# A change to a kernel

A Trainium2 kernel in raw Bass. Each change is traced through the code before it is run; then its result is given, and at the end why.

## The inputs

From the reference program:

~~~python
D_MODEL = 1024
BATCH = 1
SEQ = 2048
DEPTH = 1
CHUNK = 64
MIX_WIDTH = D_MODEL
ATTN_WIDTH = MIX_WIDTH // 2
HEAD_DIM = 64
N_Q_HEADS = ATTN_WIDTH // HEAD_DIM
N_KV_HEADS = 2
GQA_GROUP = N_Q_HEADS // N_KV_HEADS
WINDOW = 128
WINDOW_CHUNKS = WINDOW // CHUNK
ROPE_DIM = HEAD_DIM // 4
ROPE_THETA = 500000.0
HGRN_WIDTH = MIX_WIDTH - ATTN_WIDTH
HGRN_EXPAND = 128
HGRN_HEADS = HGRN_WIDTH // HGRN_EXPAND
HGRN_DK = HGRN_EXPAND
HGRN_DV = HGRN_WIDTH // HGRN_HEADS
D_FF = -(-8 * D_MODEL // (3 * 256)) * 256
RMS_EPS = 1e-6
NEG_INF = -1e30
Q_A = N_Q_HEADS * HEAD_DIM
KV_A = N_KV_HEADS * HEAD_DIM
IN_WIDTH = Q_A + 2 * KV_A + 4 * HGRN_WIDTH
SPLIT_POINTS = (Q_A, Q_A + KV_A, Q_A + 2 * KV_A, Q_A + 2 * KV_A + HGRN_WIDTH, Q_A + 2 * KV_A + 2 * HGRN_WIDTH, Q_A + 2 * KV_A + 3 * HGRN_WIDTH)
kernel_name = 'hymba_swa_sink_hgrn2_block'
_drawn_inputs = setup_inputs
def setup_inputs(seed: int = 0) -> dict:
    key = jax.random.key(seed)
    ks = jax.random.split(key, 12)
    def nrm(k, shape, scale):
        return jax.random.normal(k, shape, jnp.float32) * scale
    return {
        'x': nrm(ks[0], (BATCH, SEQ, D_MODEL), 1.0),
        'w_in': nrm(ks[1], (DEPTH, D_MODEL, IN_WIDTH), D_MODEL ** -0.5),
        'w_out': nrm(ks[2], (DEPTH, MIX_WIDTH, D_MODEL), MIX_WIDTH ** -0.5),
        'norm1_w': 1.0 + nrm(ks[3], (DEPTH, D_MODEL), 0.02),
        'norm2_w': 1.0 + nrm(ks[4], (DEPTH, D_MODEL), 0.02),
        'q_norm_w': 1.0 + nrm(ks[5], (DEPTH, HEAD_DIM), 0.02),
        'k_norm_w': 1.0 + nrm(ks[6], (DEPTH, HEAD_DIM), 0.02),
        'attn_sinks': nrm(ks[7], (DEPTH, N_Q_HEADS), 0.5),
        'hgrn_lb_logits': nrm(ks[8], (DEPTH + 1, HGRN_WIDTH), 0.5),
        'hgrn_gnorm_w': 1.0 + nrm(ks[9], (DEPTH, HGRN_DV), 0.02),
        'w_gate_up': nrm(ks[10], (DEPTH, D_MODEL, 2 * D_FF), D_MODEL ** -0.5),
        'w_down': nrm(ks[11], (DEPTH, D_FF, D_MODEL), D_FF ** -0.5),
    }
def setup_inputs(seed=0):
    import zlib
    import numpy as np
    out = dict(_drawn_inputs(seed))
    spreads = {}
    factors = {'norm1_w': 4.594,
     'norm2_w': 12.67,
     'q_norm_w': 8.0,
     'k_norm_w': 8.0,
     'attn_sinks': 8.0,
     'hgrn_gnorm_w': 5.866}
    for name, (base, spread) in spreads.items():
        noise = np.random.default_rng([zlib.crc32(name.encode()), seed]).standard_normal(out[name].shape)
        drawn = base * np.exp(spread * noise) if base else spread * noise
        out[name] = __import__('jax').numpy.asarray(drawn.astype(out[name].dtype))
    for name, factor in factors.items():
        out[name] = (out[name] * factor).astype(out[name].dtype)
    return out
~~~

## The kernel

This version passes the check below. Parts that the changes do not touch are left out, as marked.

~~~python
from contextlib import ExitStack
import numpy as np
import concourse.bass as bass
from concourse import mybir
F32 = mybir.dt.float32
F32R = mybir.dt.float32r
BF16 = mybir.dt.bfloat16
U32 = mybir.dt.uint32
ALU = mybir.AluOpType
ACT = mybir.ActivationFunctionType
AX = mybir.AxisListType
P = 128
SEQ, D = 2048, 1024
KT = D // P
CHUNK = 64
HD = 64
N_Q, N_KV = 8, 2
SLOTS = N_Q + N_KV
ROPE = HD // 4
HG = 4
D_FF = 2816
FT = D_FF // P
EPS = 1e-6
NEG = -1e30
TB = 512
NB = SEQ // TB
TT = TB // P
NC = TB // CHUNK
WC = 256
TH = 1024
HT = TH // P
CHUNKS = [("KV", 512, 256), ("QA0", 0, 256), ("QA1", 256, 256), ("F0", 1280, 128), ("F1", 1408, 128),
          ("Q01", 768, 256), ("I01", 1792, 256), ("G01", 2304, 256), ("F23", 1536, 256), ("Q23", 1024, 256),
          ("I23", 2048, 256), ("G23", 2560, 256)]
NW = len(CHUNKS) + D // WC
FIRST_HEAD = {"F0": 0, "F1": 1, "F23": 2, "Q01": 0, "Q23": 2}
HALF_CHUNKS = [n for n, c in enumerate(CHUNKS) if c[2] < WC]
WHOLE_CHUNKS = [n for n in range(NW) if n not in HALF_CHUNKS]
def chunk_name(n):
    return CHUNKS[n][0] if n < len(CHUNKS) else f"WO{n - len(CHUNKS)}"
def chunk_groups(n):
    name = chunk_name(n)
    return CHUNKS[n][2] // P if name in FIRST_HEAD else TT
GROUPS_TO = [sum(chunk_groups(m) for m in range(n)) for n in range(NW + 1)]
N_GROUPS = GROUPS_TO[NW]
CHUNK_AT = {chunk_name(n): n for n in range(NW)}
def block_steps():
    at = {}
    def after(name, group, *steps):
        at.setdefault((name, group), []).extend(steps)
# ... lines 51 to 110 left out
STEPS = block_steps()
def of_next_block(step):
    return step[0] in ("sq", "n1a", "n1b", "xT") or step[0] in ("split_hi", "split_lo") and step[1] == NW
def left_out(step, b):
    return of_next_block(step) if b == NB - 1 else step[0] == "mix"
LAST_YT_AT = 3
TR_KINDS = ("qT", "pt", "kt", "ds", "yt", "xT")
TR_USES = [s for s in STEPS if s[0] in TR_KINDS]
assert len(TR_USES) % 2 == 0
class Signal:
    def __init__(self, nc, ctx, name, per_pass, ahead=0):
        self.sem = ctx.enter_context(nc.semaphore(name))
        self.per_pass, self.ahead = per_pass, ahead
    def upto(self, n_pass, k):
        return n_pass * self.per_pass + (k + self.ahead)
class Places:
    def __init__(self, nc, at=0):
        self.nc, self.at = nc, at or (nc.sbuf_base + 63) // 64 * 64
    def put(self, name, shape, dt, at=None):
        size = int(np.prod(shape[1:])) * (2 if dt == BF16 else 4)
        offset = self.at if at is None else at
        if at is None:
            self.at += (size + 31) // 32 * 32
            assert self.at <= self.nc.sbuf_usable_end, (name, self.at)
        return self.nc.alloc_sbuf_tensor_at(name, list(shape), dt, offset=offset)
class Kept:
    def __init__(self, nc, ctx):
# ... lines 138 to 140 left out
        self.w_stage, self.stage_at = [], []
# ... lines 142 to 148 left out
        self.gu_loaded, self.first_hx_loaded = ctx.enter_context(nc.semaphore("gu_loaded0")), ctx.enter_context(nc.semaphore("first_hx_loaded"))
# ... lines 150 to 163 left out
def store_mixed(eng, hc, half, p, x, t, mixed, before, stored):
    to = hc[half].rearrange("b r q c -> r q b c")[:, p]
    eng.wait_ge(mixed, before + 1)
    eng.dma_start(to[:, 0:2], x[:, 0, :].rearrange("r (b c) -> r b c", b=2)).then_inc(stored, 16)
    eng.wait_ge(mixed, before + 2)
    eng.dma_start(to[:, 2:4], x[:, 1, :].rearrange("r (b c) -> r b c", b=2)).then_inc(stored, 16)
    eng.wait_ge(mixed, before + 3)
    eng.dma_start(to[:, 4:7], t[:]).then_inc(stored, 16)
def three_passes(pe, out, stationary, moving, tiles=range(KT), before=None, adds=False, ends=KT - 1):
    for k in tiles:
        if before is not None:
            before(k)
        pe.matmul(out, stationary[0](k), moving[0](k), start=(k == 0 and not adds), stop=False, skip_group_check=adds)
        pe.matmul(out, stationary[0](k), moving[1](k), start=False, stop=False, skip_group_check=adds)
        last = pe.matmul(out, stationary[1](k), moving[0](k), start=False, stop=(k == ends), skip_group_check=adds)
    return last
def build_phase_a(nc, ctx, dram, x_mid, hc, kept):
    def sem(name):
        return ctx.enter_context(nc.semaphore(name))
    def signal(name, per_pass, ahead=0):
        return Signal(nc, ctx, name, per_pass, ahead)
    ident, mid_ms = kept.ident, kept.mid_ms
    mem = Places(nc, kept.end)
    put = mem.put
# ... lines 188 to 261 left out
    def bank(name):
        return ctx.enter_context(nc.psum_tensor(name, [P, 512], F32))
# ... lines 264 to 338 left out
        kind = chunk_name(n)[:2] if chunk_name(n)[:2] in ("KV", "QA", "WO") else chunk_name(n)[0]
# ... lines 340 to 347 left out
        def load(n):
            m = n % NW
            if m in HALF_CHUNKS:
                sp.dma_start(w_stage[n % 2][:, :, 0:P], dram["w_half"][HALF_CHUNKS.index(m)]).then_inc(w_loaded[n % 2], 16)
            else:
                sp.dma_start(w_stage[n % 2][:, :, :], dram["w_whole"][WHOLE_CHUNKS.index(m)]).then_inc(w_loaded[n % 2], 16)
        first = dram["x_pad"][0].rearrange("(t p) d -> p t d", p=P)
# ... lines 355 to 361 left out
        def load_mix(p):
            if p > 0:
                sp.wait_ge(hc_stored, 48 * p)
            sp.dma_start(mix_x[:], mid_pairs[0, p]).then_inc(mix_in, 16)
# ... lines 366 to 388 left out
        def wait(sem, value):
            pool.wait_ge(sem, value)
            pool.sem_inc(pool_waited, 1)
        def load_rope(b):
            pool.dma_start(rope[:], dram["rope"][b:b + 1].rearrange("o p t c -> p (o t) c")).then_inc(rope_loaded, 16)
        def load_block(b):
            pool.dma_start(x_in[:], dram["x_pad"][b:b + 1].rearrange("o (t p) d -> p (o t) d", p=P)).then_inc(x_loaded, 16)
            load_rope(b)
# ... lines 397 to 406 left out
        def power(out, in_, width, ready, done, value, shape=None):
            pool.drain()
            pool.wait_ge(ready.sem, value)
            pool.tensor_tensor(out, in_, neg_half[:, 0:width], ALU.pow).then_inc(done.sem, 1)
# ... lines 411 to 417 left out
            def load_res(c, b=b):
                pool.dma_start(x_res[c % 2][:], x_cols[b:b + 1, :, :, c, :].rearrange("o p t n -> p (o t) n")).then_inc(xr_loaded[c % 2], 16)
            def store_res(c, b=b):
                wait(mid_squared.sem, mid_squared.upto(b, TT * (c + 1)))
                pool.dma_start(mid_cols[b:b + 1, :, :, c, :].rearrange("o p t n -> p (o t) n"), x_res[c % 2][:]).then_inc(xr_stored[c % 2], 16)
# ... lines 423 to 464 left out
        def split(b, n):
            s = n % 2
            loaded = b * (16 * NW // 2) + 16 * ((n + 1) // 2 + (1 - s))
            act.wait_ge(w_loaded[s], loaded)
            if n >= 1:
                act.wait_ge(pj_full.sem, pj_full.upto(b, GROUPS_TO[max(n - 1, 0)]))
            cols = P if n % NW in HALF_CHUNKS else WC
            act.activation(w_hi[s][:, :, 0:cols], w_stage[s][:, :, 0:cols], ACT.Copy).then_inc(w_hi_ready.sem, 1)
        def square_x(b, t):
            act.drain()
            if t == 0:
                act.wait_ge(x_loaded, b * 16 + 16)
            last = act.activation(junk[:], x_in[:, t, :], ACT.Square, accum_out=ss[:, t:t + 1])
            if t == TT - 1:
                last.then_inc(ss_ready.sem, 1)
        def evacuate_x(b, k, use, bank):
            act.wait_ge(tr_full.sem, tr_full.upto(b, use + 1))
            act.activation(hT_hi[:, k, :], bank[:], ACT.Copy, scale=n1w[:, k:k + 1]).then_inc(h_hi_ready.sem, 1)
# ... lines 483 to 495 left out
            def use_exp_table():
                if table[0] != "exp":
                    act.preload_act_table_set("natural_log_exp_and_others")
                table[0] = "exp"
# ... lines 500 to 611 left out
        def transpose_x(b, k, use, bank):
            if k == 0:
                pe.wait_ge(xn_ready.sem, xn_ready.upto(b, 1))
            for t in range(TT):
                last = pe.transpose(bank[:, t * P:(t + 1) * P], x_in[:, t, k * P:(k + 1) * P], ident[:])
            last.then_inc(tr_full.sem, 1)
        def bank_read(b, use):
            if use >= 2:
                read, index = tr_read[TR_USES[use - 2][0]]
                pe.wait_ge(read.sem, read.upto(b, index(TR_USES[use - 2])))
        def transpose_y(b, h, use):
            pe.wait_ge(y_nat_ready.sem, y_nat_ready.upto(b, h + 1))
            bank_read(b, use)
            for t in range(TT):
                last = pe.transpose(tr[use % 2][:, t * P:(t + 1) * P], y_nat[:, t, :], ident[:])
            last.then_inc(tr_full.sem, 1)
# ... lines 628 to 775 left out
    def _(dve):
        def split(b, n):
            s = n % 2
            cols = P if n % NW in HALF_CHUNKS else WC
            dve.wait_ge(w_hi_ready.sem, w_hi_ready.upto(b, n))
            dve.tensor_tensor(w_lo[s][:, :, 0:cols], w_stage[s][:, :, 0:cols], w_hi[s][:, :, 0:cols].bitcast(F32), ALU.subtract).then_inc(w_lo_ready.sem, 1)
        def mean_square_x(b):
            dve.wait_ge(ss_ready.sem, ss_ready.upto(b, 1))
            dve.tensor_scalar(ss[:], ss[:], 1.0 / D, EPS, ALU.mult, ALU.add).then_inc(ms_ready.sem, 1)
        def scale_x(b, t):
            if t == 0:
                dve.wait_ge(x_rs_ready.sem, x_rs_ready.upto(b, 1))
            last = dve.tensor_scalar(x_in[:, t, :], x_in[:, t, :], x_rs[:, t:t + 1], None, ALU.mult)
            if t == TT - 1:
                last.then_inc(xn_ready.sem, 1)
        def low_part(out, ps, weight, hi, ready):
            dve.scalar_tensor_tensor(out=out, in0=ps, scalar=weight, in1=hi.bitcast(F32), op0=ALU.mult, op1=ALU.subtract).then_inc(ready.sem, 1)
        def evacuate_x(b, k, bank):
            dve.wait_ge(h_hi_ready.sem, h_hi_ready.upto(b, k + 1))
            low_part(hT_lo[:, k, :], bank[:], n1w[:, k:k + 1], hT_hi[:, k, :], hT_ready)
# ... lines 796 to 822 left out
        for b in range(NB):
            use = 0
            for step in STEPS:
# ... lines 826 to 830 left out
                elif kind == "proj" and chunk_name(step[1])[:2] == "WO":
# ... lines 832 to 835 left out
                    dve.wait_ge(pj_full.sem, pj_full.upto(b, GROUPS_TO[n] + g + 1))
                    dve.tensor_tensor(x_res[c % 2][:, g, :], x_res[c % 2][:, g, :], pj[(GROUPS_TO[n] + g) % 2][:, 0:WC], ALU.add).then_inc(res_done.sem, 1)
                elif kind == "qn1":
                    t = step[1]
                    dve.wait_ge(q_sq_ready.sem, q_sq_ready.upto(b, t + 1))
                    dve.tensor_reduce(q_ss[:, t, :], qk_sq[:], AX.X, ALU.add)
                    dve.drain()
                    dve.tensor_scalar(q_ss[:, t, :], q_ss[:, t, :], 1.0 / HD, EPS, ALU.mult, ALU.add).then_inc(q_ms_ready.sem, 1)
                elif kind == "qn2":
                    t = step[1]
# ... lines 846 to 862 left out
                    dve.drain()
                    dve.tensor_tensor(q[:, :, 0:ROPE], rope_u[:], rope_v[:], ALU.add).then_inc(qk_ready.sem, 1)
                elif kind == "ha":
                    h = step[1]
                    dve.wait_ge(f_ready.sem, f_ready.upto(b, h + 1))
                    dve.tensor_scalar(f_gate[h][:], f_gate[h][:], one_less_lb[:, h:h + 1], lb[:, h:h + 1], ALU.mult, ALU.add).then_inc(fg_ready.sem, 1)
                elif kind == "hb":
                    h, s = step[1], step[1] % 2
# ... lines 871 to 879 left out
                    dve.tensor_tensor(k_end[s][:].rearrange("p (c s) -> p c s", s=CHUNK),
                                      chunks[:, :, CHUNK - 1:CHUNK].broadcast_to([P, NC, CHUNK]), chunks, ALU.subtract).then_inc(b_ready.sem, 1)
                elif kind == "hc":
                    h, s = step[1], step[1] % 2
# ... lines 884 to 889 left out
                elif kind == "sm1":
# ... lines 891 to 900 left out
                    dve.tensor_scalar(neg_top[:, s, :], top[:, s, :], -1.0, None, ALU.mult)
                    dve.tensor_tensor(sink_less[:, s, :], sink[:, kv, :], top[:, s, :], ALU.subtract).then_inc(sink_less_ready.sem, 1)
                elif kind == "sm2":
                    u, s = step[1], step[1] % 2
# ... lines 905 to 908 left out
                    dve.drain()
                    dve.tensor_tensor(prob[s][:], prob[s][:], denom[:, s, :, None].broadcast_to([P, 4, P]), ALU.mult).then_inc(prob_ready.sem, 1)
                elif kind == "pv":
                    t = step[1]
                    dve.wait_ge(yA_hi_ready.sem, yA_hi_ready.upto(b, t + 1))
                    split_cols = "p j (c q) -> p j c q"
                    dve.tensor_tensor(yA_lo[:, :, t * P:(t + 1) * P].rearrange(split_cols, c=2),
                                      pvb[:].rearrange("p (c j q) -> p j c q", c=2, j=4),
                                      yA_hi[:, :, t * P:(t + 1) * P].rearrange(split_cols, c=2).bitcast(F32), ALU.subtract).then_inc(yA_ready.sem, 1)
                elif kind == "att":
                    h = step[1]
# ... lines 920 to 932 left out
                elif kind == "on1":
                    h = step[1]
                    dve.wait_ge(o_sq_ready.sem, o_sq_ready.upto(b, h + 1))
                    dve.tensor_scalar(o_ss[:], o_ss[:], 1.0 / P, EPS, ALU.mult, ALU.add).then_inc(o_ms_ready.sem, 1)
                elif kind == "on2":
                    h = step[1]
                    dve.wait_ge(o_rs_ready.sem, o_rs_ready.upto(b, h + 1))
                    dve.tensor_tensor(y_nat[:], hb[:].rearrange("p (t c) -> p t c", c=P), o_rs[:, :, None].broadcast_to([P, TT, P]), ALU.mult).then_inc(hb_read.sem, 1)
                elif kind == "on3":
                    h = step[1]
# ... lines 943 to 967 left out
            dve.drain()
            dve.tensor_scalar(mid_ms[:, b * TT:(b + 1) * TT], mid_sum[:], 1.0 / D, EPS, ALU.mult, ALU.add).then_inc(mid_ready.sem, 1)
PRODUCTS = ("P1", "P6", "P5", "P2", "P7", "P3", "P4")
RIGHT = ("B11", "T2", "T1", "B21", "T3", "B22", "T4")
HC = ("B11", "B21", "T3", "B22", "T1", "T2", "T4")
LEFT = {"P1": (1, 0), "P6": (1, 1), "P5": (1, 2), "P2": (2, 0), "P7": (2, 2), "P3": (2, 3), "P4": (2, 1)}
BANK = {"P1": "A", "P6": "B", "P5": "C", "P2": "A", "P7": "B", "P3": "C", "P4": "D"}
ADDS = ("P2", "P7", "P3")
UNITS = 2 * FT
NP = len(PRODUCTS)
PAIRS = 4
K2 = KT // 2
TURNS = {(0, i): (0, i + 2) for i in range(5)}
TURNS.update({(FT - 1, i): (1, i - 1) for i in range(1, 7)})
TURNS[(FT, 0)] = (1, 6)
MIX_AT = (4, 7, 10, 13)
PAIRS_FF = FT // 2
TILES = 8
STAGES = ("P1", "P6", "P7", "P2", "P5", "P3", "P4")
A_SUMS = ("A11", "S2", "S3", "A12", "S1", "S4", "A22")
W_BLOCKS = ("B22", "B12", "B11", "B21")
W_SPAN = {"P1": (2, 1), "P6": (0, 3), "P7": (0, 2), "P2": (3, 1), "P5": (1, 2), "P3": (0, 1), "P4": (0, 4)}
ADDS_ON = ("P6", "P7", "P3")
INTO = {"P1": ("C11",), "P6": ("C12",), "P7": ("C21", "C22"), "P2": ("C11",), "P5": ("C22",), "P3": ("C12",), "P4": ("C21",)}
LAST_INTO = {"P2": "C11", "P5": "C22", "P3": "C12", "P4": "C21"}
FIRST_STAGES = 3
RES_SEMS = 4
STEPS_DOWN = TILES * len(STAGES)
def weight_batches():
    batches = []
    for s, name in enumerate(STAGES):
        n = max(4 // W_SPAN[name][1], 1)
        firsts = range(0, PAIRS_FF, n)
        for j, k in enumerate(firsts):
            at = None if s == 0 else TILES * (s - 1) + j * 6 // len(firsts)
            batches.append((s, k, min(n, PAIRS_FF - k), at))
    return batches
BATCHES = weight_batches()
FIRST_BATCHES = [b for b, batch in enumerate(BATCHES) if batch[3] is None]
def batches_at(step):
    return [b for b, batch in enumerate(BATCHES) if batch[3] == step]
def batch_of(s, k):
    return next(b for b, (stage, first, n, _) in enumerate(BATCHES) if stage == s and first <= k < first + n)
def first_into(step):
    return INTO[STAGES[step // TILES]] if step < TILES * FIRST_STAGES else ()
def residuals_to(step):
    return sum(len(first_into(n)) for n in range(step % RES_SEMS, step + 1, RES_SEMS))
def sums_before(step):
    return sum(len(INTO[STAGES[n // TILES]]) for n in range(step))
def done(unit, product):
    return NP * unit + PRODUCTS.index(product) + 1
class Ffn:
    def __init__(self, nc, ctx, dram, x_mid, hc, out, kept):
        self.dram = dram
        self.ident, self.mid_ms, self.rs = kept.ident, kept.mid_ms, kept.rs
        mem = Places(nc, kept.end)
        put = mem.put
# ... lines 1025 to 1035 left out
        mixed_w_at = mem.at
# ... lines 1037 to 1047 left out
        self.t_hi, self.t_lo = [], []
        for g in range(6):
            kept_k = 4 if g % 3 < 2 else PAIRS_FF - 8
            self.t_hi.append(put(f"b_t_hi{g}", [P, kept_k, 512], F32R, at=h_at[g]))
            self.t_lo.append(put(f"b_t_lo{g}", [P, kept_k, 512], F32R, at=h_at[g] + 8192))
        self.raw = [put(f"b_raw{i}", [P, 4, 512], F32, at=kept.stage_at[i]) for i in range(2)]
        sum_size = PAIRS_FF * P * 4
        self.s_hi, self.s_lo = [], []
        for i, at in enumerate((mixed_w_at, w1_at)):
            self.s_hi.append(put(f"b_s_hi{i}", [P, PAIRS_FF, P], F32R, at=at))
            self.s_lo.append(put(f"b_s_lo{i}", [P, PAIRS_FF, P], F32R, at=at + sum_size))
        self.s_stage = [put(f"b_s_stage{i}", [P, PAIRS_FF, P], F32, at=at) for i, at in enumerate((mixed_w_at + 24576 - sum_size, mixed_w_at + 2 * sum_size))]
        spare = [h_at[2] + 6144, h_at[2] + 8192 + 6144, h_at[5] + 6144, h_at[5] + 8192 + 6144]
        homes = {"C11": [h_at[6] + 2048 * g for g in range(TILES)], "C12": [w2_at + 2048 * g for g in range(TILES)],
                 "C22": [tail_at + 2048 * g for g in range(TILES)],
                 "C21": spare + [tail_at + 2048 * (TILES + g) for g in range(4)]}
        self.c = {name: [put(f"b_{name}_{g}", [P, 512], F32, at=at) for g, at in enumerate(homes[name])] for name in homes}
        self.hx_bank = [ctx.enter_context(nc.psum_tensor(f"b_hx_bank{s}", [P, D], F32)) for s in range(2)]
        self.bank = {name: ctx.enter_context(nc.psum_tensor(f"b_bank_{name}", [P, 512], F32)) for name in "ABCD"}
        self.down = [self.hx_bank[i // 2][:, (i % 2) * 512:(i % 2 + 1) * 512] for i in range(4)] + [self.bank[name][:] for name in "ABCD"]
        self.hc = hc
        self.s_dram = nc.dram_tensor("a_sums", [len(STAGES), 2, 4, P, PAIRS_FF, P], F32, kind="Internal").ap()
        self.mid_pairs = x_mid.rearrange("(h two q p) d -> h q p two d", h=2, two=2, q=PAIRS, p=P)
        self.mid_tiles = x_mid.rearrange("(h two t p) (n c) -> two n h t p c", h=2, two=2, t=4, p=P, n=2)
        self.out_tiles = out.rearrange("(h two t p) (n c) -> two n h t p c", h=2, two=2, t=4, p=P, n=2)
        def sem(name):
            return ctx.enter_context(nc.semaphore(name))
        self.n2w_in, self.first_hx_loaded = sem("b_n2w_in"), kept.first_hx_loaded
# ... lines 1076 to 1086 left out
        self.up_half_ready = sem("up_half_ready")
        self.silu_ready = [sem(f"silu_ready{i}") for i in range(2)]
        self.a_ready, self.sums_ready = sem("a_ready"), sem("sums_ready")
        self.a_stored = [[sem(f"a_stored{odd}{i}") for i in range(2)] for odd in range(2)]
        self.sum_stored = [sem(f"sum_stored{i}") for i in range(2)]
        self.t_loaded = [sem(f"t_loaded{i}") for i in range(2)]
        self.t_mixed, self.t_hi_ready, self.t_ready = sem("t_mixed"), sem("t_hi_ready"), sem("t_ready")
        self.s_loaded = [sem(f"s_loaded{i}") for i in range(2)]
        self.s_hi_ready, self.s_ready = sem("s_hi_ready"), sem("s_ready")
        self.step_done = sem("step_done")
        self.c_loaded = [sem(f"c_loaded{i}") for i in range(RES_SEMS)]
        self.c_added, self.y_stored = sem("c_added"), sem("y_stored")
def wait_from(eng, semaphore, value):
    if value > 0:
        eng.wait_ge(semaphore, value)
def build_ffn(nc, ctx, dram, x_mid, hc, out, kept):
# ... lines 1103 to 1105 left out
    def _(sp):
        def load_weights(unit):
            if unit >= 2:
                sp.wait_ge(f.w2_ready, 2 * (unit - 2) + 1)
            sp.dma_start(f.gu_stage[unit % 2][:], dram["w_gu"][unit % FT]).then_inc(f.gu_loaded[unit % 2], 16)
        def store(name, unit, tile, stored):
            to = f.s_dram[A_SUMS.index(name), unit // FT].rearrange("t p j c -> p t j c")[:, :, unit % FT // 2, :]
            sp.dma_start(to, tile[:].rearrange("p (t c) -> p t c", c=P)).then_inc(stored, 16)
        def store_a(unit):
            pair = unit // 2
            if unit % 2 == 0:
                sp.wait_ge(f.a_ready, 2 * unit + 1)
                store("A11", unit, f.a[0][0], f.a_stored[0][0])
                sp.wait_ge(f.sums_ready, 4 * pair + 1)
                store("S3", unit, f.gate[1], f.sum_stored[1])
            else:
                sp.wait_ge(f.a_ready, 2 * unit + 1)
                store("A12", unit, f.a[1][0], f.a_stored[1][0])
                sp.wait_ge(f.a_ready, 2 * unit + 2)
                store("A22", unit, f.a[1][1], f.a_stored[1][1])
                sp.wait_ge(f.sums_ready, 4 * pair + 2)
                store("S1", unit, f.a[0][1], f.a_stored[0][1])
                sp.wait_ge(f.sums_ready, 4 * pair + 3)
                store("S2", unit, f.gate[0], f.sum_stored[0])
                sp.wait_ge(f.sums_ready, 4 * pair + 4)
                store("S4", unit, f.gate[1], f.sum_stored[1])
        def load_sums(n):
            s, g = n // TILES, n % TILES
            if n == 0:
                sp.wait_ge(f.hx_full, 2 * 2 * NP)
            elif n == 1:
                sp.wait_ge(f.w2_ready, 2 * UNITS)
            else:
                sp.wait_ge(f.s_ready, n - 1)
            if s == 0 and g in (0, 4):
                sp.wait_ge(f.a_stored[0][0], 16 * PAIRS_FF * (g // 4 + 1))
            sp.dma_start(f.s_stage[n % 2][:], f.s_dram[s, g // 4, g % 4]).then_inc(f.s_loaded[n % 2], 16)
        def load_raw(b):
            s, k, n, _ = BATCHES[b]
            first, blocks = W_SPAN[STAGES[s]]
            if b == 0:
                sp.wait_ge(f.w2_ready, 2 * (UNITS - 1))
            elif b == 1:
                sp.wait_ge(f.hx_full, 2 * 2 * NP)
            else:
                sp.wait_ge(f.t_ready, b - 1)
            sp.dma_start(f.raw[b % 2][:, 0:n * blocks, :].rearrange("p (k b) c -> p k b c", b=blocks),
                         dram["w_dn"][k:k + n, :, first:first + blocks, :].rearrange("k p b c -> p k b c")).then_inc(f.t_loaded[b % 2], 16)
        def load_residual(n):
            for name in first_into(n):
                g = n % TILES
                sp.dma_start(f.c[name][g][:], f.mid_tiles[int(name[1]) - 1, int(name[2]) - 1, g // 4, g % 4]).then_inc(f.c_loaded[n % RES_SEMS], 16)
        load_weights(1)
        sp.dma_start(f.n2w[:], dram["n2w"]).then_inc(f.n2w_in, 16)
        for unit in range(UNITS):
            if unit + 2 < UNITS:
                load_weights(unit + 2)
            if unit == UNITS - 1:
                load_raw(0)
                load_raw(1)
                load_sums(0)
            if unit > 0:
                store_a(unit - 1)
        load_sums(1)
        load_raw(2)
        load_sums(2)
        load_raw(3)
        load_raw(4)
        sp.wait_ge(f.product_done, done(UNITS - 1, "P4"))
        for n in range(3):
            load_residual(n)
        store_a(UNITS - 1)
        for n in range(STEPS_DOWN):
# ... lines 1179 to 1188 left out
            if STAGES[n // TILES] in LAST_INTO:
                name, g = LAST_INTO[STAGES[n // TILES]], n % TILES
                sp.wait_ge(f.c_added, sums_before(n + 1))
                sp.dma_start(f.out_tiles[int(name[1]) - 1, int(name[2]) - 1, g // 4, g % 4], f.c[name][g][:]).then_inc(f.y_stored, 16)
        sp.wait_ge(f.y_stored, 16 * 4 * TILES)
    @blk.gpsimd
    def _(pool):
        def load_mix(p):
            if p == 0:
                pool.wait_ge(f.hx_full, 2 * NP)
            else:
                pool.wait_ge(f.hc_stored, 48 * p)
            pool.dma_start(f.mix_x[:], f.mid_pairs[1, p]).then_inc(f.mix_in, 16)
        def load_hx(half, q):
            if q >= 2:
                pool.wait_ge(f.hx_full, 2 * (NP * half + q - 1))
            pool.dma_start(f.hx[q % 2][:], f.hc[half, HC.index(RIGHT[q])]).then_inc(f.hx_loaded[q % 2], 16)
        for q in range(1, NP):
            load_hx(0, q)
# ... lines 1208 to 1218 left out
    def _(act):
        def w1_high(unit):
            act.wait_ge(f.gu_loaded[unit % 2], 16 * (unit // 2 + 1))
            if unit > 0:
                act.wait_ge(f.product_done, done(unit - 1, "P5"))
            act.activation(f.w1_hi[:, 0, :], f.gu_stage[unit % 2][:, 1, :], ACT.Copy).then_inc(f.w1_hi_ready, 1)
            act.wait_ge(f.mixed_w_ready, unit + 1)
            act.activation(f.w1_hi[:, 1:3, :], f.mixed_w[:, 0:2, :], ACT.Copy).then_inc(f.w1_hi_ready, 1)
        def w2_high(unit):
            if unit > 0:
                act.wait_ge(f.product_done, done(unit - 1, "P4"))
            act.activation(f.w2_hi[:, 0:2, :], f.gu_stage[unit % 2][:, 2:4, :], ACT.Copy).then_inc(f.w2_hi_ready, 1)
            act.activation(f.w2_hi[:, 2:4, :], f.mixed_w[:, 2:4, :], ACT.Copy).then_inc(f.w2_hi_ready, 1)
        def h_high(half, q):
            for part in range(2):
                at = 2 * (NP * half + q) + part
                act.wait_ge(f.hx_full, at + 1)
                if half and part == 0:
                    act.wait_ge(f.product_done, NP * (FT - 1) + q + 1)
                act.activation(f.h_hi[q][:, 2 * part:2 * part + 2, :], f.hx_bank[part][:].rearrange("p (k c) -> p k c", c=512), ACT.Copy).then_inc(f.h_hi_ready, 1)
        def turned(unit, i):
            if (unit, i) in TURNS:
                h_high(*TURNS[(unit, i)])
        def high_weights(b):
            s, k, n, _ = BATCHES[b]
            blocks = W_SPAN[STAGES[s]][1]
            if s == 0:
                act.wait_ge(f.product_done, done(UNITS - 1, ("P1", "P6", "P5")[k // 4]))
            elif s == 1:
                act.wait_ge(f.product_done, done(UNITS - 1, "P4"))
            else:
                act.wait_ge(f.step_done, TILES * (s - 1))
            if blocks == 1:
                act.wait_ge(f.t_loaded[b % 2], 16 * (b // 2 + 1))
            else:
                act.wait_ge(f.t_mixed, sum(W_SPAN[STAGES[BATCHES[i][0]]][1] > 1 for i in range(b + 1)))
            full = f.raw[b % 2][:, 0:n * blocks, :].rearrange("p (k b) c -> p k b c", b=blocks)[:, :, 0, :]
            act.activation(f.t_hi[3 * (s % 2) + k // 4][:, k % 4:k % 4 + n, :], full, ACT.Copy).then_inc(f.t_hi_ready, 1)
        def high_sums(n):
            if n == 0:
                act.wait_ge(f.w2_ready, 2 * UNITS)
            elif n == 1:
                act.wait_ge(f.product_done, done(UNITS - 1, "P5"))
            else:
                act.wait_ge(f.step_done, n - 1)
            act.wait_ge(f.s_loaded[n % 2], 16 * (n // 2 + 1))
            act.activation(f.s_hi[n % 2][:], f.s_stage[n % 2][:], ACT.Copy).then_inc(f.s_hi_ready, 1)
        w1_high(0)
        h_high(0, 0)
        w2_high(0)
        h_high(0, 1)
        for unit in range(UNITS):
            if unit > 0:
                w2_high(unit)
                turned(unit - 1, 6)
            act.wait_ge(f.product_done, done(unit, "P1"))
            wait_from(act, f.u3_ready, unit)
            act.activation(f.s1[:], f.bank["A"][:], ACT.Copy).then_inc(f.s1_ready, 1)
            turned(unit, 0)
            turned(unit, 1)
            if unit == UNITS - 1:
                high_weights(0)
                high_sums(0)
                high_weights(1)
            act.wait_ge(f.product_done, done(unit, "P5"))
            wait_from(act, f.up_half_ready, 2 * unit)
            act.activation(f.s5[:], f.bank["C"][:], ACT.Copy).then_inc(f.s5_ready, 1)
            turned(unit, 2)
            if unit + 1 < UNITS:
                w1_high(unit + 1)
            act.wait_ge(f.product_done, done(unit, "P2"))
            wait_from(act, f.a_ready, 2 * unit - 1)
            wait_from(act, f.sum_stored[0], 16 * (unit // 2))
# ... lines 1292 to 1307 left out
    def _(pe):
        def turn(half, q):
            for part in range(2):
                at = NP * half + q
                wait_from(pe, f.h_ready, 2 * (at - 1) + part + 1)
                if part == 0:
                    if at == 0:
# ... lines 1315 to 1352 left out
        def down(n):
# ... lines 1354 to 1357 left out
            if s > 0:
                pe.wait_ge(f.c_added, sums_before(n - TILES + 1))
            elif g == 4:
                pe.wait_ge(f.silu_ready[0], UNITS)
# ... lines 1362 to 1368 left out
            for k in range(PAIRS_FF):
                if g == 0:
                    pe.wait_ge(f.t_ready, batch_of(s, k) + 1)
                t_hi, t_lo = f.t_hi[x + k // 4][:, k % 4, :], f.t_lo[x + k // 4][:, k % 4, :]
                pe.matmul(out, s_hi[:, k, :], t_hi, start=(k == 0 and not adds), stop=False, skip_group_check=adds)
# ... lines 1374 to 1378 left out
        for unit in range(UNITS):
# ... lines 1380 to 1386 left out
    def _(dve):
        def low(out, full, hi, ready):
            dve.tensor_tensor(out, full, hi.bitcast(F32), ALU.subtract).then_inc(ready, 1)
        def mix(p):
            if p == 0:
                dve.wait_ge(f.rs_ready, 1)
                dve.wait_ge(f.n2w_in, 16)
            dve.wait_ge(f.mix_in, 16 * (p + 1))
            for part in range(2):
                mix_tokens(dve, f.mix_x, f.mix_t, f.rs, HT + p, f.n2w, f.mixed, part)
        def mix_weights(unit):
            w, s = f.gu_stage[unit % 2], f.mixed_w
            dve.wait_ge(f.gu_loaded[unit % 2], 16 * (unit // 2 + 1))
            wait_from(dve, f.w1_ready, 2 * unit)
            wait_from(dve, f.w2_ready, 2 * unit)
            dve.tensor_tensor(s[:, 1, :], w[:, 0, :], w[:, 3, :], ALU.add)
            dve.tensor_tensor(s[:, 2, :], w[:, 1, :], w[:, 0, :], ALU.subtract)
            dve.drain()
            dve.tensor_tensor(s[:, 0, :], s[:, 1, :], w[:, 1, :], ALU.subtract)
            dve.drain()
            dve.tensor_tensor(s[:, 3, :], w[:, 2, :], s[:, 0, :], ALU.subtract).then_inc(f.mixed_w_ready, 1)
        def w1_low(unit):
            dve.wait_ge(f.w1_hi_ready, 2 * unit + 1)
            low(f.w1_lo[:, 0, :], f.gu_stage[unit % 2][:, 1, :], f.w1_hi[:, 0, :], f.w1_ready)
            dve.wait_ge(f.w1_hi_ready, 2 * unit + 2)
            low(f.w1_lo[:, 1:3, :], f.mixed_w[:, 0:2, :], f.w1_hi[:, 1:3, :], f.w1_ready)
        def w2_low(unit):
            dve.wait_ge(f.w2_hi_ready, 2 * unit + 1)
            low(f.w2_lo[:, 0:2, :], f.gu_stage[unit % 2][:, 2:4, :], f.w2_hi[:, 0:2, :], f.w2_ready)
            dve.wait_ge(f.w2_hi_ready, 2 * unit + 2)
            low(f.w2_lo[:, 2:4, :], f.mixed_w[:, 2:4, :], f.w2_hi[:, 2:4, :], f.w2_ready)
        def h_low(half, q):
            for part in range(2):
                dve.wait_ge(f.h_hi_ready, 2 * (NP * half + q) + part + 1)
                low(f.h_lo[q][:, 2 * part:2 * part + 2, :], f.hx_bank[part][:].rearrange("p (k c) -> p k c", c=512), f.h_hi[q][:, 2 * part:2 * part + 2, :], f.h_ready)
        def turned(unit, i):
            if (unit, i) in TURNS:
                h_low(*TURNS[(unit, i)])
        def up_halves(unit):
            dve.wait_ge(f.u3_ready, unit + 1)
            a, stored = f.a[unit % 2], f.a_stored[unit % 2]
            dve.wait_ge(f.product_done, done(unit, "P4"))
            wait_from(dve, stored[0], 16 * (unit // 2))
            dve.tensor_tensor(a[0][:], f.u3[:], f.bank["D"][:], ALU.subtract).then_inc(f.up_half_ready, 1)
            dve.wait_ge(f.s5_ready, unit + 1)
            wait_from(dve, stored[1], 16 * (unit // 2))
            dve.tensor_tensor(a[1][:], f.u3[:], f.s5[:], ALU.add).then_inc(f.up_half_ready, 1)
        def a_products(unit):
            a = f.a[unit % 2]
            for i in range(2):
                dve.wait_ge(f.up_half_ready, 2 * unit + i + 1)
                dve.wait_ge(f.silu_ready[i], unit + 1)
                dve.tensor_tensor(a[i][:], a[i][:], f.gate[i][:], ALU.mult).then_inc(f.a_ready, 1)
        def a_sums(unit):
            even, odd = f.a
            dve.wait_ge(f.a_ready, 2 * unit + 2)
            if unit % 2 == 0:
                dve.tensor_tensor(f.gate[1][:], even[0][:], even[1][:], ALU.subtract).then_inc(f.sums_ready, 1)
            else:
                at = 4 * (unit // 2)
                dve.wait_ge(f.sums_ready, at + 1)
                dve.tensor_tensor(even[1][:], even[1][:], odd[1][:], ALU.add).then_inc(f.sums_ready, 1)
                dve.wait_ge(f.sums_ready, at + 2)
                dve.tensor_tensor(f.gate[0][:], even[1][:], even[0][:], ALU.subtract).then_inc(f.sums_ready, 1)
                dve.wait_ge(f.sums_ready, at + 3)
                dve.tensor_tensor(f.gate[1][:], odd[0][:], f.gate[0][:], ALU.subtract).then_inc(f.sums_ready, 1)
        def weights(b):
            s, k, n, _ = BATCHES[b]
            blocks = W_SPAN[STAGES[s]][1]
            parts = f.raw[b % 2][:, 0:n * blocks, :].rearrange("p (k b) c -> p k b c", b=blocks)
            full = parts[:, :, 0, :]
            if blocks > 1:
                dve.wait_ge(f.t_loaded[b % 2], 16 * (b // 2 + 1))
                for i in range(1, blocks):
                    if i > 1:
                        dve.drain()
                    last = dve.tensor_tensor(full, full, parts[:, :, i, :], (ALU.subtract, ALU.add, ALU.subtract)[i - 1])
                last.then_inc(f.t_mixed, 1)
            g, rows = 3 * (s % 2) + k // 4, slice(k % 4, k % 4 + n)
            dve.wait_ge(f.t_hi_ready, b + 1)
            low(f.t_lo[g][:, rows, :], full, f.t_hi[g][:, rows, :], f.t_ready)
        def low_sums(n):
            dve.wait_ge(f.s_hi_ready, n + 1)
            low(f.s_lo[n % 2][:], f.s_stage[n % 2][:], f.s_hi[n % 2][:], f.s_ready)
        def add_sums(n):
            s, g = n // TILES, n % TILES
            name = STAGES[s]
            dve.wait_ge(f.step_done, n + 1)
            if n < TILES * FIRST_STAGES:
                dve.wait_ge(f.c_loaded[n % RES_SEMS], 16 * residuals_to(n))
            for into in INTO[name]:
                c = f.c[into][g][:]
                dve.tensor_tensor(c, c, f.down[g], ALU.subtract if name == "P4" else ALU.add).then_inc(f.c_added, 1)
        mix_weights(0)
        w1_low(0)
# ... lines 1482 to 1484 left out
        for unit in range(UNITS):
# ... lines 1486 to 1492 left out
            dve.wait_ge(f.s1_ready, unit + 1)
            dve.wait_ge(f.product_done, done(unit, "P6"))
            wait_from(dve, f.silu_ready[1], unit)
            dve.tensor_tensor(f.u2[:], f.s1[:], f.bank["B"][:], ALU.add).then_inc(f.u2_ready, 1)
            turned(unit, 1)
            if unit > 0:
# ... lines 1499 to 1509 left out
            if unit in MIX_AT:
                mix(MIX_AT.index(unit))
            wait_from(dve, f.up_half_ready, 2 * unit)
            dve.wait_ge(f.product_done, done(unit, "P7"))
            dve.tensor_tensor(f.u3[:], f.s1[:], f.bank["B"][:], ALU.add).then_inc(f.u3_ready, 1)
            turned(unit, 4)
            dve.wait_ge(f.u2_ready, unit + 1)
            dve.wait_ge(f.product_done, done(unit, "P3"))
            dve.tensor_tensor(f.u2[:], f.u2[:], f.bank["C"][:], ALU.add).then_inc(f.late_gate_ready, 1)
            turned(unit, 5)
        weights(2)
        up_halves(UNITS - 1)
        a_products(UNITS - 1)
        a_sums(UNITS - 1)
        for n in range(STEPS_DOWN):
            if n + 1 < STEPS_DOWN:
                low_sums(n + 1)
# ... lines 1527 to 1529 left out
def build(nc, dram, out):
    x_mid = nc.dram_tensor("x_mid", [SEQ, D], F32, kind="Internal").ap()
    hc = nc.dram_tensor("hc", [2, len(HC), P, PAIRS, 512], F32, kind="Internal").ap()
    with ExitStack() as both:
        kept = Kept(nc, both)
        with ExitStack() as ctx:
            build_phase_a(nc, ctx, dram, x_mid, hc, kept)
        with ExitStack() as ctx:
            build_ffn(nc, ctx, dram, x_mid, hc, out, kept)
def rope_table():
    half = ROPE // 2
    inv = np.float32(500000.0) ** (-np.arange(half, dtype=np.float32) * np.float32(2.0) / np.float32(ROPE))
    angle = np.arange(SEQ, dtype=np.float32)[:, None] * inv[None, :].astype(np.float32)
    c, s = np.cos(angle).astype(np.float32), np.sin(angle).astype(np.float32)
    table = np.concatenate([c, c, -s, s], axis=1).reshape(NB, TT, P, 4 * half).transpose(0, 2, 1, 3)
    return np.ascontiguousarray(table)
def laid_out(x, w_in, w_out, norm1_w, norm2_w, q_norm_w, k_norm_w, attn_sinks, hgrn_lb_logits, hgrn_gnorm_w,
# ... lines 1547 to 1551 left out
    rows = np.concatenate([heads.transpose(1, 0, 2, 3).reshape(N_Q * HD, D), w_out[N_Q * HD:]])
# ... lines 1553 to 1558 left out
    return {
# ... lines 1560 to 1565 left out
        "qk_weight_T": np.tile(np.concatenate([np.ones((2, ROPE), np.float32), qk_weight[:, ROPE:]], axis=1).T, (2, 1)),
# ... lines 1567 to 1575 left out
def kernel(**inputs):
    import concourse.bacc as bacc
    from concourse.bass_utils import run_bass_kernel_spmd
    nc = bacc.Bacc("TRN2", target_bir_lowering=False, num_devices=1)
    arrays = {k: np.ascontiguousarray(a) for k, a in laid_out(**inputs).items()}
    dram = {k: nc.dram_tensor(k, a.shape, mybir.dt.from_np(a.dtype), kind="ExternalInput").ap() for k, a in arrays.items()}
    out = nc.dram_tensor("y", (SEQ, D), F32, kind="ExternalOutput").ap()
    build(nc, dram, out)
    r = run_bass_kernel_spmd(nc, [arrays], core_ids=[0])
    return r.results[0]["y"].reshape(1, SEQ, D)
~~~

## The check

Each version is built for the chip and then run in the instruction-level simulator with its race detector on. The run must end, and the outputs must be finite and agree with the reference within bounds. A version can fail by a data race, a semaphore race, a deadlock, NaN or inf, wrong values, a read of memory that it has not written, or a refusal by the build. The simulator fills memory that was never written with NaN and refuses most reads of bytes that still belong to an earlier tile. The race detector takes semaphore waits and drains, with what follows from them, as order. Queue order serves between TensorE's matmuls and transposes, except in the row-tile case below; on another engine it does not order a compute instruction's write after an earlier compute instruction's read, whatever the distance. It also counts as data races, when nothing orders them, two engines on one PSUM bank and 32-partition quadrant, reads included; two matmuls from different row tiles of one tiling mode into one bank and quadrant; and two Pool instructions in which different Q7 cores both read or both write the same 16 partitions, the cores being counted from each operand's start partition. A wait on an engine's compute instruction covers its earlier compute instructions. Most reads of SBUF or PSUM bytes last written under another tensor's name are refused, padding included.

## Change 1, to the kernel above

~~~diff
--- before.py
+++ after.py
@@ -986,7 +986,9 @@
 STAGES = ("P1", "P6", "P7", "P2", "P5", "P3", "P4")
 A_SUMS = ("A11", "S2", "S3", "A12", "S1", "S4", "A22")
 W_BLOCKS = ("B22", "B12", "B11", "B21")
-W_SPAN = {"P1": (2, 1), "P6": (0, 3), "P7": (0, 2), "P2": (3, 1), "P5": (1, 2), "P3": (0, 1), "P4": (0, 4)}
+W_SUMS = ("T1", "T2", "T3", "T4")
+RIGHT_OF = {"P1": "B11", "P6": "T2", "P7": "T3", "P2": "B21", "P5": "T1", "P3": "B22", "P4": "T4"}
+W_SUMS_AT = (23, 24) + tuple(range(25, 42, 2))
 ADDS_ON = ("P6", "P7", "P3")
 INTO = {"P1": ("C11",), "P6": ("C12",), "P7": ("C21", "C22"), "P2": ("C11",), "P5": ("C22",), "P3": ("C12",), "P4": ("C21",)}
 LAST_INTO = {"P2": "C11", "P5": "C22", "P3": "C12", "P4": "C21"}
@@ -995,15 +997,11 @@
 STEPS_DOWN = TILES * len(STAGES)
 def weight_batches():
     batches = []
-    for s, name in enumerate(STAGES):
-        n = max(4 // W_SPAN[name][1], 1)
-        firsts = range(0, PAIRS_FF, n)
-        for j, k in enumerate(firsts):
-            at = None if s == 0 else TILES * (s - 1) + j * 6 // len(firsts)
-            batches.append((s, k, min(n, PAIRS_FF - k), at))
+    for s in range(len(STAGES)):
+        for j, k in enumerate(range(0, PAIRS_FF, 4)):
+            batches.append((s, k, min(4, PAIRS_FF - k), TILES * (s - 1) + 2 * j if s else None))
     return batches
 BATCHES = weight_batches()
-FIRST_BATCHES = [b for b, batch in enumerate(BATCHES) if batch[3] is None]
 def batches_at(step):
     return [b for b, batch in enumerate(BATCHES) if batch[3] == step]
 def batch_of(s, k):
@@ -1051,6 +1049,8 @@
             self.t_hi.append(put(f"b_t_hi{g}", [P, kept_k, 512], F32R, at=h_at[g]))
             self.t_lo.append(put(f"b_t_lo{g}", [P, kept_k, 512], F32R, at=h_at[g] + 8192))
         self.raw = [put(f"b_raw{i}", [P, 4, 512], F32, at=kept.stage_at[i]) for i in range(2)]
+        self.w_blocks = put("b_w_blocks", [P, 4, 512], F32, at=kept.stage_at[1])
+        self.w_sums = put("b_w_sums", [P, 2, 512], F32, at=mixed_w_at + 16384)
         sum_size = PAIRS_FF * P * 4
         self.s_hi, self.s_lo = [], []
         for i, at in enumerate((mixed_w_at, w1_at)):
@@ -1066,6 +1066,7 @@
         self.bank = {name: ctx.enter_context(nc.psum_tensor(f"b_bank_{name}", [P, 512], F32)) for name in "ABCD"}
         self.down = [self.hx_bank[i // 2][:, (i % 2) * 512:(i % 2 + 1) * 512] for i in range(4)] + [self.bank[name][:] for name in "ABCD"]
         self.hc = hc
+        self.w_sums_dram = nc.dram_tensor("w_sums", [PAIRS_FF, P, 4, 512], F32, kind="Internal").ap()
         self.s_dram = nc.dram_tensor("a_sums", [len(STAGES), 2, 4, P, PAIRS_FF, P], F32, kind="Internal").ap()
         self.mid_pairs = x_mid.rearrange("(h two q p) d -> h q p two d", h=2, two=2, q=PAIRS, p=P)
         self.mid_tiles = x_mid.rearrange("(h two t p) (n c) -> two n h t p c", h=2, two=2, t=4, p=P, n=2)
@@ -1090,7 +1091,8 @@
         self.a_stored = [[sem(f"a_stored{odd}{i}") for i in range(2)] for odd in range(2)]
         self.sum_stored = [sem(f"sum_stored{i}") for i in range(2)]
         self.t_loaded = [sem(f"t_loaded{i}") for i in range(2)]
-        self.t_mixed, self.t_hi_ready, self.t_ready = sem("t_mixed"), sem("t_hi_ready"), sem("t_ready")
+        self.t_hi_ready, self.t_ready = sem("t_hi_ready"), sem("t_ready")
+        self.w_blocks_in, self.w_sums_ready, self.w_sums_stored = sem("w_blocks_in"), sem("w_sums_ready"), sem("w_sums_stored")
         self.s_loaded = [sem(f"s_loaded{i}") for i in range(2)]
         self.s_hi_ready, self.s_ready = sem("s_hi_ready"), sem("s_ready")
         self.step_done = sem("step_done")
@@ -1142,15 +1144,28 @@
             sp.dma_start(f.s_stage[n % 2][:], f.s_dram[s, g // 4, g % 4]).then_inc(f.s_loaded[n % 2], 16)
         def load_raw(b):
             s, k, n, _ = BATCHES[b]
-            first, blocks = W_SPAN[STAGES[s]]
             if b == 0:
                 sp.wait_ge(f.w2_ready, 2 * (UNITS - 1))
             elif b == 1:
+                sp.wait_ge(f.w_sums_stored, 48 * PAIRS_FF)
+            else:
+                sp.wait_ge(f.t_ready, b - 1)
+            name = RIGHT_OF[STAGES[s]]
+            blocks = dram["w_dn"][:, :, W_BLOCKS.index(name), :] if name in W_BLOCKS else f.w_sums_dram[:, :, W_SUMS.index(name), :]
+            sp.dma_start(f.raw[b % 2][:, 0:n, :], blocks[k:k + n].rearrange("k p c -> p k c")).then_inc(f.t_loaded[b % 2], 16)
+        def load_blocks(k):
+            if k == 0:
                 sp.wait_ge(f.hx_full, 2 * 2 * NP)
             else:
-                sp.wait_ge(f.t_ready, b - 1)
-            sp.dma_start(f.raw[b % 2][:, 0:n * blocks, :].rearrange("p (k b) c -> p k b c", b=blocks),
-                         dram["w_dn"][k:k + n, :, first:first + blocks, :].rearrange("k p b c -> p k b c")).then_inc(f.t_loaded[b % 2], 16)
+                sp.wait_ge(f.w_sums_stored, 48 * k)
+            sp.dma_start(f.w_blocks[:], dram["w_dn"][k]).then_inc(f.w_blocks_in, 16)
+        def store_w_sums(k):
+            sp.wait_ge(f.w_sums_ready, 3 * k + 1)
+            sp.dma_start(f.w_sums_dram[k, :, 0:2], f.w_sums[:]).then_inc(f.w_sums_stored, 16)
+            sp.wait_ge(f.w_sums_ready, 3 * k + 2)
+            sp.dma_start(f.w_sums_dram[k, :, 2], f.w_blocks[:, 0, :]).then_inc(f.w_sums_stored, 16)
+            sp.wait_ge(f.w_sums_ready, 3 * k + 3)
+            sp.dma_start(f.w_sums_dram[k, :, 3], f.w_blocks[:, 3, :]).then_inc(f.w_sums_stored, 16)
         def load_residual(n):
             for name in first_into(n):
                 g = n % TILES
@@ -1166,6 +1181,13 @@
                 load_sums(0)
             if unit > 0:
                 store_a(unit - 1)
+            if unit + 1 == W_SUMS_AT[0]:
+                load_blocks(0)
+            if unit in W_SUMS_AT:
+                k = W_SUMS_AT.index(unit)
+                store_w_sums(k)
+                if k + 1 < PAIRS_FF:
+                    load_blocks(k + 1)
         load_sums(1)
         load_raw(2)
         load_sums(2)
@@ -1241,19 +1263,14 @@
                 h_high(*TURNS[(unit, i)])
         def high_weights(b):
             s, k, n, _ = BATCHES[b]
-            blocks = W_SPAN[STAGES[s]][1]
             if s == 0:
                 act.wait_ge(f.product_done, done(UNITS - 1, ("P1", "P6", "P5")[k // 4]))
             elif s == 1:
                 act.wait_ge(f.product_done, done(UNITS - 1, "P4"))
             else:
                 act.wait_ge(f.step_done, TILES * (s - 1))
-            if blocks == 1:
-                act.wait_ge(f.t_loaded[b % 2], 16 * (b // 2 + 1))
-            else:
-                act.wait_ge(f.t_mixed, sum(W_SPAN[STAGES[BATCHES[i][0]]][1] > 1 for i in range(b + 1)))
-            full = f.raw[b % 2][:, 0:n * blocks, :].rearrange("p (k b) c -> p k b c", b=blocks)[:, :, 0, :]
-            act.activation(f.t_hi[3 * (s % 2) + k // 4][:, k % 4:k % 4 + n, :], full, ACT.Copy).then_inc(f.t_hi_ready, 1)
+            act.wait_ge(f.t_loaded[b % 2], 16 * (b // 2 + 1))
+            act.activation(f.t_hi[3 * (s % 2) + k // 4][:], f.raw[b % 2][:, 0:n, :], ACT.Copy).then_inc(f.t_hi_ready, 1)
         def high_sums(n):
             if n == 0:
                 act.wait_ge(f.w2_ready, 2 * UNITS)
@@ -1452,19 +1469,19 @@
                 dve.tensor_tensor(f.gate[1][:], odd[0][:], f.gate[0][:], ALU.subtract).then_inc(f.sums_ready, 1)
         def weights(b):
             s, k, n, _ = BATCHES[b]
-            blocks = W_SPAN[STAGES[s]][1]
-            parts = f.raw[b % 2][:, 0:n * blocks, :].rearrange("p (k b) c -> p k b c", b=blocks)
-            full = parts[:, :, 0, :]
-            if blocks > 1:
-                dve.wait_ge(f.t_loaded[b % 2], 16 * (b // 2 + 1))
-                for i in range(1, blocks):
-                    if i > 1:
-                        dve.drain()
-                    last = dve.tensor_tensor(full, full, parts[:, :, i, :], (ALU.subtract, ALU.add, ALU.subtract)[i - 1])
-                last.then_inc(f.t_mixed, 1)
-            g, rows = 3 * (s % 2) + k // 4, slice(k % 4, k % 4 + n)
+            g = 3 * (s % 2) + k // 4
             dve.wait_ge(f.t_hi_ready, b + 1)
-            low(f.t_lo[g][:, rows, :], full, f.t_hi[g][:, rows, :], f.t_ready)
+            low(f.t_lo[g][:], f.raw[b % 2][:, 0:n, :], f.t_hi[g][:], f.t_ready)
+        def w_sums(k, part):
+            w, t = f.w_blocks, f.w_sums
+            if part == 0:
+                dve.wait_ge(f.w_blocks_in, 16 * (k + 1))
+                dve.tensor_tensor(t[:, 0, :], w[:, 1, :], w[:, 2, :], ALU.subtract)
+                dve.drain()
+                dve.tensor_tensor(t[:, 1, :], w[:, 0, :], t[:, 0, :], ALU.subtract).then_inc(f.w_sums_ready, 1)
+            else:
+                dve.tensor_tensor(w[:, 0, :], w[:, 0, :], w[:, 1, :], ALU.subtract).then_inc(f.w_sums_ready, 1)
+                dve.tensor_tensor(w[:, 3, :], t[:, 1, :], w[:, 3, :], ALU.subtract).then_inc(f.w_sums_ready, 1)
         def low_sums(n):
             dve.wait_ge(f.s_hi_ready, n + 1)
             low(f.s_lo[n % 2][:], f.s_stage[n % 2][:], f.s_hi[n % 2][:], f.s_ready)
@@ -1513,10 +1530,14 @@
             dve.wait_ge(f.product_done, done(unit, "P7"))
             dve.tensor_tensor(f.u3[:], f.s1[:], f.bank["B"][:], ALU.add).then_inc(f.u3_ready, 1)
             turned(unit, 4)
+            if unit in W_SUMS_AT:
+                w_sums(W_SUMS_AT.index(unit), 0)
             dve.wait_ge(f.u2_ready, unit + 1)
             dve.wait_ge(f.product_done, done(unit, "P3"))
             dve.tensor_tensor(f.u2[:], f.u2[:], f.bank["C"][:], ALU.add).then_inc(f.late_gate_ready, 1)
             turned(unit, 5)
+            if unit in W_SUMS_AT:
+                w_sums(W_SUMS_AT.index(unit), 1)
         weights(2)
         up_halves(UNITS - 1)
         a_products(UNITS - 1)
~~~

### Trace

1. The hunks in order, without judgement:
   - Constants: `W_SPAN` goes. `W_SUMS`, `RIGHT_OF` and `W_SUMS_AT` come.
   - `weight_batches`: every stage is cut by 4 k-tiles, and `FIRST_BATCHES` goes.
   - `Ffn`: SBUF `w_blocks` (8192 B at `stage_at[1]`), SBUF `w_sums` (4096 B at `mixed_w_at + 16384`), DRAM `w_sums_dram`. `t_mixed` is replaced by `w_blocks_in`, `w_sums_ready` and `w_sums_stored`.
   - SP: `load_raw` loads one block; new `load_blocks` and `store_w_sums`; calls at units 22 to 41.
   - ACT `high_weights` reads `raw` directly. DVE `weights` loses the sums, and `w_sums(k, part)` is new with two calls per unit in `W_SUMS_AT`.

2. Constants. `(23, 24) + range(25, 42, 2)` gives 23, 24, 25, 27, 29, 31, 33, 35, 37, 39, 41, which is 11 units and equals `PAIRS_FF`. Block order is B22, B12, B11, B21. The old P6 was B22 - B12 + B11, P7 B22 - B12, P5 B12 - B11, P4 B22 - B12 + B11 - B21. The new T1 = w1 - w2 = B12 - B11, T2 = w0 - T1, T3 = w0 - w1, T4 = T2 - w3. `RIGHT_OF` maps P5, P6, P7, P4 to T1, T2, T3, T4. The algebra matches, and the stores put them at DRAM indices 0:2, 2, 3, as `W_SUMS.index` expects.

3. Batches. Each stage gives k = 0, 4, 8 with n = 4, 4, 3, so 21 in all. `kept_k` is 4, 4, 3 for the `t_hi` groups, so `t_hi[...][:]` against `raw[:, 0:n, :]` agrees in shape. For s = 1 the steps are 0, 2, 4, and for s = 6 they are 40, 42, 44. ACT for s = 2 waits for `step_done` 8, and its first batch is at step 8, where stage 0 has finished. The first batches are still 0, 1, 2. Whether unseen lines use `FIRST_BATCHES` or `W_SPAN` is not shown, and nothing is concluded from it.

4. Where does `w_sums` lie? With `sum_size` = 11·128·4 = 5632, `s_stage[0]` covers offsets 18944 to 24576 and `s_stage[1]` covers 11264 to 16896. `w_sums` covers 16384 to 20480 and overlaps both. The earlier owner is in left-out lines, but the first `s_stage[0]` load was guarded by `hx_full` 28. `load_blocks(0)` carries the same wait, and DVE writes `w_sums` only after `w_blocks_in`, so that guard carries over to the upper part. The guard for 16384 to 18944 depends partly on left-out placement. At the other end, `load_sums(0)` follows `load_raw(1)` on SP, which waits for `w_sums_stored` 48·11 = 528. Every store has then landed, and `w_sums_ready` 33 has been passed. `load_sums(1)` comes later. This overlap is ordered.

5. `w_blocks` and `raw[1]` share bytes. The first `w_blocks` DMA waits for `hx_full` 2·2·7 = 28, the wait `raw[1]` used to have. The first `raw[1]` DMA waits for 528, after all reads of `w_blocks`. `raw[1]` is read only after its own DMA, so the read finds its own name's bytes. `t_loaded` counts stay 16·(b//2 + 1) per parity.

6. SP counts. k = 0: `load_blocks(0)` at iteration 22 brings `w_blocks_in` to 16. Iteration 23 waits for `w_sums_ready` 1, 2, 3, issues three stores (48), then `load_blocks(1)` waits for 48. k = 5 (unit 31) waits for 16, 17, 18 and then 288. k = 10 (unit 41) waits for 31, 32, 33, and no further load follows. Only full sums with no later store in flight are waited for, so the DMA skill page's warning about a shared semaphore does not bite. DRAM sums are read first by batch 3, after 528.

7. Deadlock? DVE at unit 24 waits for `w_blocks_in` 32, issued at the end of SP iteration 23. That iteration needs `store_a(22)` and the part 1 sums of DVE unit 23, both earlier than DVE's wait. Weights for unit 25 were loaded at the top of that iteration. No cycle shows in the printed lines.

8. DVE, unit 23, k = 0, part 0: `t[:, 0] = w[:, 1] - w[:, 2]`, a drain, then `t[:, 1] = w[:, 0] - t[:, 0]` raising `w_sums_ready` to 1. The read of `t[:, 0]` is behind the drain. That second instruction reads `w[:, 0]`. No drain follows it.

9. Part 1 begins with `dve.tensor_tensor(w[:, 0, :], w[:, 0, :], w[:, 1, :], ALU.subtract)`, which writes `w[:, 0]`. Is this write ordered after part 0's read of `w[:, 0]`? Between them stand `wait_ge(f.u2_ready, unit + 1)`, `wait_ge(f.product_done, done(unit, "P3"))`, the `u2` addition and `turned(unit, 5)`.
   - `u2_ready` 24 comes from a DVE instruction issued before part 0, so it covers nothing of part 0.
   - `product_done` comes from PE. It would help only if PE had waited, directly or through another engine, on a DVE increment at or after part 0's last instruction. The only such increment is `w_sums_ready`, and its only printed waiter is SP in `store_w_sums`. What follows there is DMA stores and then `load_blocks(1)`, which itself needs part 1. `product` is left out, but the semaphore is new and no changed line on PE waits on it.
   - `TURNS` has keys only for units 0, 21 and 22, so `turned(23, 5)` issues nothing.

10. Does queue order suffice? The check's detector does not take DVE queue order for a write after an earlier read, at any distance, so the intervening `u2` addition does not help. The surrounding code acts accordingly: `a_sums` waits for `sums_ready` at + 1 before overwriting `even[1]`, which its own earlier DVE instruction read, and `u3` is rewritten only behind `up_half_ready`. In the new part 1 there is no wait for `w_sums_ready` 3k + 1 and no drain. The 512 fp32 columns of `w_blocks[:, 0]` are thus read and rewritten with nothing ordering the two.

11. The last instruction of part 1 reads `t[:, 1]`, written in part 0, again with no drain or wait. The VectorE skill page warns that the pipeline flush does not make a same-engine read-after-write safe, though it measured one intervening DVE op as enough on silicon. Two intervene here. Values are therefore likely right, and this read is at most a second unordered pair.

12. Legality of the new operands: all DVE operands are SBUF fp32 with step 1, starting at partition 0, so there are no quadrant or PSUM concerns. The DMAs are plain fp32 on SP with contiguous 512-element rows.

13. Weighing. Layout, counts, algebra and DMA ordering hold as far as printed. The write of `w[:, 0]` over part 0's read is unordered for every k from 0 to 10 and is met first at unit 23, on every schedule. It precedes any use of the down weights. The forecast is a data race on `w_blocks[:, 0, :]` between two VectorE instructions, with the undrained `t[:, 1]` read ranked behind it.

Verdict before the run: it fails with a data race (chance of passing: 9 in 100).

### Result

The version failed with a data race.

~~~text
RaceCondition: Single-core race (core 0)
READ(b_w_sums_10734) without proper synchronization with prior op WRITE(b_w_sums_10734) which is DVE instruction #1442, but this READ is only synchronized with DVE instructions through #1441.
Prior Instruction I-20476 : DVE TensorTensor out=[dt.float32@b_w_sums_10734_set+512:[[1024, 128], [1, 512]]] in=[dt.float32@b_w_blocks_10733_set:[[2048, 128], [1, 512]], dt.float32@b_w_sums_10734_set:[[1024, 128], [1, 512]]] op=AluOpType.subtract  update:S[w_sums_ready]++1
Current Instruction I-20481 : DVE TensorTensor out=[dt.float32@b_w_blocks_10733_set+1536:[[2048, 128], [1, 512]]] in=[dt.float32@b_w_sums_10734_set+512:[[1024, 128], [1, 512]], dt.float32@b_w_blocks_10733_set+1536:[[2048, 128], [1, 512]]] op=AluOpType.subtract  update:S[w_sums_ready]++1
~~~

## Trying a fix

Step 11 found it: instruction #1442 is part 0's write of `t[:, 1, :]` and I-20481 is part 1's last subtraction, reading `b_w_sums` while ordered only through #1441. One wait for `w_sums_ready` 3k + 1 opening part 1 orders this read and step 9's overwrite of `w[:, 0, :]`.

~~~diff
--- before.py
+++ after.py
@@ -1481,4 +1481,5 @@
                 dve.tensor_tensor(t[:, 1, :], w[:, 0, :], t[:, 0, :], ALU.subtract).then_inc(f.w_sums_ready, 1)
             else:
+                dve.wait_ge(f.w_sums_ready, 3 * k + 1)
                 dve.tensor_tensor(w[:, 0, :], w[:, 0, :], w[:, 1, :], ALU.subtract).then_inc(f.w_sums_ready, 1)
                 dve.tensor_tensor(w[:, 3, :], t[:, 1, :], w[:, 3, :], ALU.subtract).then_inc(f.w_sums_ready, 1)
~~~

Part 0 raises `w_sums_ready` to 3k + 1 earlier in the same DVE stream, so the wait cannot deadlock, and the increments to 3k + 2 and 3k + 3 come after it. It covers both operands that part 1 shares with part 0. The next k is ordered through SP's stores and `w_blocks_in`. No count or space changes. The remaining risk is a fault hidden so far, such as the placement of `w_sums` over left-out tensors or a left-out use of removed names. Chance of passing: 88 in 100.

The patched version passed the check.

The run confirms that the one wait closes the reported pair; it did not test the overwrite of `w[:, 0, :]` alone, and the patched version was not run on a chip. This is a cure that adds one wait per k and gives up no part of the change. "Both operands that part 1 shares with part 0" is inexact: `w[:, 1, :]` is shared too, but both parts only read it.

## Why change 1 failed

The deciding rule comes from the check: waits and drains make order, and DVE queue position does not, here for a read after a write. Before the change, `weights` kept its chained subtractions together, with a drain before each later one. On the chip, the Trainium skill's VectorE page measured one intervening DVE op as enough to remove a stale read, and two intervene, so likely only the checker objects.

The trace in hindsight. The forecast of a data race was right, but it led with another pair: steps 10 and 13 put the overwrite of `w[:, 0]` first ("is met first at unit 23"). The message names the read that step 13 "ranked behind it". Why the `w[:, 0]` pair was not reported is not shown. Both lack the same order, and the patched version's wait orders both.

Step 9, "The only such increment is `w_sums_ready`", is false: the `u2` addition raises `late_gate_ready` after part 0. It comes after the `product_done` wait, so the conclusion stands.

Steps 4 and 9 rested partly on left-out lines (earlier owners of the bytes; `product`). The patched version's pass settles the doubts about layout, counts and deadlock in the simulator only.

When a change splits a computation on one engine other than TensorE into two parts placed apart, check that a wait or a drain, directly or through another engine, orders the parts wherever both touch the same bytes and at least one of them writes, since a drain inside the first part covers only what came before it.
